# Earlier pre-forming of the second set's T1 weight sum in DRAM, split into copy and accumulate halves, with a shorter weight-split lead in the first FFN set

A Trainium2 kernel in raw Bass, reviewed for correctness before it was run.

## The reference

~~~python
import jax
import jax.numpy as jnp
from jax import lax
import numpy as np
D_MODEL = 1024
BATCH = 1
SEQ = 256
DEPTH = 1
ATTN_HEADS = 8
ATTN_HEAD_DIM = 64
ATTN_WIDTH = ATTN_HEADS * ATTN_HEAD_DIM
MOBA_BLOCK = 256
MOBA_TOP_K = 3
Q_BLOCK = 128
MLSTM_HEADS = 4
MLSTM_HEAD_DIM = 128
MLSTM_WIDTH = MLSTM_HEADS * MLSTM_HEAD_DIM
MLSTM_CHUNK = 128
CONV_WIDTH = 4
FFN_HIDDEN = -(-8 * D_MODEL // (3 * 256)) * 256
NORM_EPS = 1e-6
IN_SPLITS = (ATTN_WIDTH, ATTN_WIDTH, ATTN_WIDTH,
             MLSTM_WIDTH, MLSTM_WIDTH, MLSTM_WIDTH, MLSTM_WIDTH,
             MLSTM_HEADS, MLSTM_HEADS, D_MODEL, D_MODEL)
IN_WIDTH = sum(IN_SPLITS)
kernel_name = 'hybrid_moba_mlstm_swiglu'
def rms_norm(x, g):
    xf = x.astype(jnp.float32)
    y = xf * lax.rsqrt(jnp.mean(xf * xf, axis=-1, keepdims=True) + NORM_EPS)
    return (y * g.astype(jnp.float32)).astype(x.dtype)
def to_heads(t, n_heads):
    b, s, w = t.shape
    return t.reshape(b, s, n_heads, w // n_heads).transpose(0, 2, 1, 3)
def from_heads(t):
    b, h, s, d = t.shape
    return t.transpose(0, 2, 1, 3).reshape(b, s, h * d)
def causal_depthwise_conv(x, w):
    width = w.shape[0]
    s = x.shape[1]
    xp = jnp.pad(x, ((0, 0), (width - 1, 0), (0, 0)))
    y = xp[:, 0:s] * w[0]
    for j in range(1, width):
        y = y + xp[:, j:j + s] * w[j]
    return y
def moba_attention(q, k, v, slopes):
    b, h, s, d = q.shape
    n_blk = -(-s // MOBA_BLOCK)
    s_pad = n_blk * MOBA_BLOCK
    pad = ((0, 0), (0, 0), (0, s_pad - s), (0, 0))
    k_pad = jnp.pad(k, pad)
    v_pad = jnp.pad(v, pad)
    k_blk = k_pad.reshape(b, h, n_blk, MOBA_BLOCK, d)
    v_blk = v_pad.reshape(b, h, n_blk, MOBA_BLOCK, d)
    k_mean = jnp.mean(k_blk.astype(jnp.float32), axis=3)
    top_k = min(MOBA_TOP_K, n_blk)
    n_sel = top_k * MOBA_BLOCK
    n_q = s // Q_BLOCK
    q_chunks = jnp.moveaxis(q.reshape(b, h, n_q, Q_BLOCK, d), 2, 0)
    b_ix = jnp.arange(b)[:, None, None, None]
    h_ix = jnp.arange(h)[None, :, None, None]
    blk_ids = jnp.arange(n_blk)
    key_off = jnp.arange(MOBA_BLOCK)
    scale = d ** -0.5
    slope = slopes[None, :, None, None]
    def one_block(args):
        q_i, q_blk = args
        t = q_blk * Q_BLOCK + jnp.arange(Q_BLOCK)
        own = (q_blk * Q_BLOCK) // MOBA_BLOCK
        qf = q_i.astype(jnp.float32)
        gate = jnp.einsum('bhqd,bhnd->bhqn', qf, k_mean)
        gate = jnp.where(blk_ids < own, gate, -jnp.inf)
        _, idx = lax.top_k(gate, top_k)
        k_sel = k_blk[b_ix, h_ix, idx].reshape(b, h, Q_BLOCK, n_sel, d)
        v_sel = v_blk[b_ix, h_ix, idx].reshape(b, h, Q_BLOCK, n_sel, d)
        pos_sel = (idx[..., None] * MOBA_BLOCK + key_off).reshape(b, h, Q_BLOCK, n_sel)
        valid_sel = jnp.repeat(jnp.arange(top_k) < own, MOBA_BLOCK)
        s_sel = jnp.einsum('bhqd,bhqkd->bhqk', qf, k_sel.astype(jnp.float32)) * scale
        s_sel = s_sel - slope * (t[:, None] - pos_sel)
        s_sel = jnp.where(valid_sel, s_sel, -jnp.inf)
        k_own = lax.dynamic_slice_in_dim(k_pad, own * MOBA_BLOCK, MOBA_BLOCK, axis=2)
        v_own = lax.dynamic_slice_in_dim(v_pad, own * MOBA_BLOCK, MOBA_BLOCK, axis=2)
        pos_own = own * MOBA_BLOCK + key_off
        s_own = jnp.einsum('bhqd,bhkd->bhqk', qf, k_own.astype(jnp.float32)) * scale
        s_own = s_own - slope * (t[:, None] - pos_own[None, :])
        s_own = jnp.where(pos_own[None, :] <= t[:, None], s_own, -jnp.inf)
        p = jax.nn.softmax(jnp.concatenate([s_sel, s_own], axis=-1), axis=-1)
        o = (jnp.einsum('bhqk,bhqkd->bhqd', p[..., :n_sel], v_sel.astype(jnp.float32))
             + jnp.einsum('bhqk,bhkd->bhqd', p[..., n_sel:], v_own.astype(jnp.float32)))
        return o.astype(q.dtype)
    out = lax.map(one_block, (q_chunks, jnp.arange(n_q)))
    return jnp.moveaxis(out, 0, 2).reshape(b, h, s, d)
def mlstm_chunkwise(q, k, v, log_i, log_f):
    b, h, s, d = q.shape
    L = MLSTM_CHUNK
    nc = s // L
    def chunks(t):
        return jnp.moveaxis(t.reshape((b, h, nc, L) + t.shape[3:]), 2, 0)
    qf = q.astype(jnp.float32)
    kf = k.astype(jnp.float32) * (d ** -0.5)
    vf = v.astype(jnp.float32)
    bcum = jnp.moveaxis(jnp.cumsum(log_f.reshape(b, h, nc, L), axis=-1), 2, 0)
    causal = jnp.tril(jnp.ones((L, L), dtype=bool))
    def step(carry, xs):
        C, n, m = carry
        qc, kc, vc, ic, bc = xs
        dmat = bc[..., :, None] - bc[..., None, :] + ic[..., None, :]
        dmat = jnp.where(causal, dmat, -jnp.inf)
        inter = bc + m[..., None]
        m_t = jnp.maximum(inter, jnp.max(dmat, axis=-1))
        w_intra = jnp.exp(dmat - m_t[..., None])
        w_inter = jnp.exp(inter - m_t)
        sc = jnp.einsum('bhtd,bhsd->bhts', qc, kc) * w_intra
        num = (w_inter[..., None] * jnp.einsum('bhtd,bhde->bhte', qc, C)
               + jnp.einsum('bhts,bhse->bhte', sc, vc))
        den = w_inter * jnp.einsum('bhtd,bhd->bht', qc, n) + jnp.sum(sc, axis=-1)
        h_out = num / jnp.maximum(jnp.abs(den), jnp.exp(-m_t))[..., None]
        b_last = bc[..., -1]
        g = b_last[..., None] - bc + ic
        m_new = jnp.maximum(b_last + m, jnp.max(g, axis=-1))
        w_s = jnp.exp(g - m_new[..., None])
        decay = jnp.exp(b_last + m - m_new)
        C = decay[..., None, None] * C + jnp.einsum('bhs,bhsd,bhse->bhde', w_s, kc, vc)
        n = decay[..., None] * n + jnp.einsum('bhs,bhsd->bhd', w_s, kc)
        return (C, n, m_new), h_out
    init = (jnp.zeros((b, h, d, d), jnp.float32),
            jnp.zeros((b, h, d), jnp.float32),
            jnp.zeros((b, h), jnp.float32))
    _, hs = lax.scan(step, init, (chunks(qf), chunks(kf), chunks(vf), chunks(log_i), bcum))
    return jnp.moveaxis(hs, 0, 2).reshape(b, h, s, d)
def head_layer_norm(h, g):
    mu = jnp.mean(h, axis=-1, keepdims=True)
    var = jnp.mean(jnp.square(h - mu), axis=-1, keepdims=True)
    nh, dh = h.shape[1], h.shape[3]
    return (h - mu) * lax.rsqrt(var + NORM_EPS) * g.astype(jnp.float32).reshape(nh, dh)[None, :, None, :]
def setup_inputs(seed: int = 0) -> dict:
    key = jax.random.key(seed)
    ks = jax.random.split(key, 16)
    f32 = jnp.float32
    nrm = lambda k, shp: jax.random.normal(k, shp, f32)
    return {
        'x': nrm(ks[0], (BATCH, SEQ, D_MODEL)),
        'mix_norm_g': 1.0 + 0.02 * nrm(ks[1], (DEPTH, D_MODEL)),
        'w_in': nrm(ks[2], (DEPTH, D_MODEL, IN_WIDTH)) * D_MODEL ** -0.5,
        'conv_qk': nrm(ks[3], (DEPTH, CONV_WIDTH, 2 * MLSTM_WIDTH)) * CONV_WIDTH ** -0.5,
        'b_igate': 0.1 * nrm(ks[4], (DEPTH, MLSTM_HEADS)),
        'b_fgate': jnp.linspace(3.0, 6.0, MLSTM_HEADS, dtype=f32)[None, :] + 0.1 * nrm(ks[5], (DEPTH, MLSTM_HEADS)),
        'mlstm_norm_g': 1.0 + 0.02 * nrm(ks[6], (DEPTH, MLSTM_WIDTH)),
        'w_out_attn': nrm(ks[7], (DEPTH, ATTN_WIDTH, D_MODEL)) * ATTN_WIDTH ** -0.5,
        'w_out_mlstm': nrm(ks[8], (DEPTH, MLSTM_WIDTH, D_MODEL)) * MLSTM_WIDTH ** -0.5,
        'w_o': nrm(ks[9], (DEPTH, D_MODEL, D_MODEL)) * D_MODEL ** -0.5,
        'ffn_norm_g': 1.0 + 0.02 * nrm(ks[10], (DEPTH, D_MODEL)),
        'w_ffn_gate': nrm(ks[11], (DEPTH, D_MODEL, FFN_HIDDEN)) * D_MODEL ** -0.5,
        'w_ffn_up': nrm(ks[12], (DEPTH, D_MODEL, FFN_HIDDEN)) * D_MODEL ** -0.5,
        'w_ffn_down': nrm(ks[13], (DEPTH, FFN_HIDDEN, D_MODEL)) * FFN_HIDDEN ** -0.5,
        'final_norm_g': 1.0 + 0.02 * nrm(ks[14], (D_MODEL,)),
    }
def reference(x, mix_norm_g, w_in, conv_qk, b_igate, b_fgate, mlstm_norm_g,
              w_out_attn, w_out_mlstm, w_o, ffn_norm_g, w_ffn_gate, w_ffn_up,
              w_ffn_down, final_norm_g):
    f32 = jnp.float32
    slopes = jnp.exp2(-8.0 * jnp.arange(1, ATTN_HEADS + 1, dtype=f32) / ATTN_HEADS)
    split_points = np.cumsum(IN_SPLITS)[:-1].tolist()
    for layer in range(DEPTH):
        h = rms_norm(x, mix_norm_g[layer])
        proj = h @ w_in[layer]
        (q_a, k_a, v_a, q_m, k_m, v_m, o_m, i_m, f_m, g_a, g_m) = jnp.split(proj, split_points, axis=-1)
        y_a = from_heads(moba_attention(to_heads(q_a, ATTN_HEADS), to_heads(k_a, ATTN_HEADS),
                                        to_heads(v_a, ATTN_HEADS), slopes))
        qk_m = jax.nn.silu(causal_depthwise_conv(jnp.concatenate([q_m, k_m], axis=-1), conv_qk[layer]))
        q_m, k_m = jnp.split(qk_m, 2, axis=-1)
        log_i = (i_m.astype(f32) + b_igate[layer].astype(f32)).transpose(0, 2, 1)
        log_f = jax.nn.log_sigmoid(f_m.astype(f32) + b_fgate[layer].astype(f32)).transpose(0, 2, 1)
        h_m = mlstm_chunkwise(to_heads(q_m, MLSTM_HEADS), to_heads(k_m, MLSTM_HEADS),
                              to_heads(v_m, MLSTM_HEADS), log_i, log_f)
        h_m = h_m * jax.nn.sigmoid(to_heads(o_m, MLSTM_HEADS).astype(f32))
        y_m = from_heads(head_layer_norm(h_m, mlstm_norm_g[layer])).astype(x.dtype)
        merged = (jax.nn.sigmoid(g_a) * (y_a @ w_out_attn[layer])
                  + jax.nn.sigmoid(g_m) * (y_m @ w_out_mlstm[layer]))
        x = x + merged @ w_o[layer]
        h = rms_norm(x, ffn_norm_g[layer])
        x = x + (jax.nn.silu(h @ w_ffn_gate[layer]) * (h @ w_ffn_up[layer])) @ w_ffn_down[layer]
    return rms_norm(x, final_norm_g)
_drawn_inputs = setup_inputs
def setup_inputs(seed=0):
    import zlib
    import numpy as np
    out = dict(_drawn_inputs(seed))
    spreads = {}
    factors = {'mix_norm_g': 2.738,
     'b_igate': 64.0,
     'mlstm_norm_g': 5.43,
     'ffn_norm_g': 4.402,
     'final_norm_g': 8.265}
    for name, (base, spread) in spreads.items():
        noise = np.random.default_rng([zlib.crc32(name.encode()), seed]).standard_normal(out[name].shape)
        drawn = base * np.exp(spread * noise) if base else spread * noise
        out[name] = jnp.asarray(drawn.astype(out[name].dtype))
    for name, factor in factors.items():
        out[name] = (out[name] * factor).astype(out[name].dtype)
    return out
~~~

## The kernel before

This version passed the check below.

Parts that the change does not touch are left out, as marked.

~~~python
from contextlib import ExitStack
import concourse.bass as bass
from concourse import mybir
ALU = mybir.AluOpType
ACT = mybir.ActivationFunctionType
F32 = mybir.dt.float32
F32R = mybir.dt.float32r
BF16 = mybir.dt.bfloat16
P = 128
S = 256
T = S // P
D = 1024
KT = D // P
H_A, D_A = 8, 64
H_M, D_M = 4, 128
W_A, W_M = H_A * D_A, H_M * D_M
CONV = 4
F = 2816
EPS = 1e-6
MASKED = -1e30
LOWEST = -3.0e38
Q_A, K_A, V_A = 0, W_A, 2 * W_A
Q_M = 3 * W_A
K_M, V_M, O_M = Q_M + W_M, Q_M + 2 * W_M, Q_M + 3 * W_M
I_M = Q_M + 4 * W_M
G_A = I_M + 2 * H_M
G_M = G_A + D
CH = 2048
RAW = 3
RING = 6
BLOCKS = [Q_M, K_M, Q_A, K_A, V_A, V_M, O_M, G_A, G_A + 512]
FEATURE_MAJOR = 4
GATES = 7
NB = len(BLOCKS)
C_GM = 2 * NB
GM = {name: C_GM + n for n, name in enumerate(("B11", "T1", "T2", "B22", "T3", "B21", "T4"))}
C_OUT = C_GM + len(GM)
C_WO = C_OUT + 4
C_FFN = C_WO + 4
SETS = 5
PLAIN = 1
SUMS = ("T1", "T2", "T3", "T4")
AHEAD_FORMED = {("T1", 0): ("B12", "B11"), ("T3", 0): ("B22", "B12"), ("T2", 0): ("B22", ("T1", 0)), ("T4", 0): ("B21", ("T2", 0)), ("T1", 1): ("B12", "B11")}
STORED = {form: n for n, form in enumerate(AHEAD_FORMED)}
STEP = {("T1", 0): (6, 7), ("T3", 0): (14, 15), ("T2", 0): (16, 17), ("T4", 0): (18, 19), ("T1", 1): (24, 26)}
QUARTERS = tuple(slice(D // 4 * n, D // 4 * (n + 1)) for n in range(4))
HALVES = (slice(0, D // 2), slice(D // 2, D))
WARM = 23
AHEAD = 4
def slot_of(c):
    return c % RING
def places():
    names = [("NG", 0), ("NU", 0)]
    for p in range(SETS):
        before, after = ([], [("dN", 0)]) if p == 0 else ([("dA", p - 1)], [("dB", p - 1)])
        names += [("B11", p), ("T1", p), ("T2", p), ("B22", p)] + before + [("T3", p)]
        names += after + [("B21", p), ("T4", p)] if p + 1 < SETS else [("B21", p), ("T4", p)] + after
    names += [("dA", SETS - 1), ("dB", SETS - 1)]
    return {name: C_FFN + n for n, name in enumerate(names)}
AT = places()
C_SETS = C_FFN + 3
def lo_place(name, p):
    return 2 * AT[name, p]
def grown(name, p):
    return name == "T4" and 0 < p < SETS - 1
SUMMED = [(name, p) for p in range(SETS) for name in SUMS if not grown(name, p) and (name, p) not in STORED]
def sum_count(name, p):
    return SUMMED.index((name, p)) + 1
def sums_ahead(name, p):
    sums = {"T1": ("T1", "T2"), "T2": ("T3",), "B21": ("T4",)}.get(name, ())
    return [part for part in sums if (part, p) in SUMMED]
FORM = {c: form for form, c in AT.items()}
def early():
    where, value = {}, [0] * RAW
    def place(c, buf, freed):
        value[buf] += 1
        where[c] = (buf, 16 * value[buf], freed)
    for c in range(C_GM):
        place(c, c % RAW, max(c - RAW + 1, 0))
    place(GM["B11"], 0, C_GM - 2)
    place(GM["B22"], 1, C_GM - 1)
    place(GM["B21"], 2, C_GM)
    order = (1, 0, 2)
    for n, name in enumerate(("B22", "T3", "B21")):
        place(C_OUT + n, order[n], GM[name] + 1)
    for c in range(C_OUT + RAW, C_SETS):
        place(c, order[(c - C_OUT) % RAW], c - RAW + 1)
    return where
EARLY = early()
def landings():
    last = [max(c for c in EARLY if EARLY[c][0] == r) for r in range(RAW)]
    free = [(2 * c, "lo", c + 1) for c in last] + [(2 * C_FFN + 3, "normed", 4), (2 * C_FFN - 9, "num", H_M)]
    value = [EARLY[c][1] // 16 for c in last] + [0, 0]
    where = {}
    def place(name, p, use):
        buf = min(range(RAW + 2), key=lambda n: free[n][0])
        value[buf] += 1
        where[name, p] = (buf, 16 * value[buf], *free[buf][1:])
        free[buf] = lo_place(use, p), "lo", AT[use, p] + 1
    for c in range(C_SETS, C_FFN + len(AT)):
        name, p = FORM[c]
        if name == "B11":
            place("B11", p, "T3")
            place("T1" if ("T1", p) in STORED else "B12", p, "T1")
            place("B22", p, "B22")
        elif (name, p) == ("T1", 0):
            place("T1", p, "T1")
            place("B22", p, "B22")
        elif name not in SUMS + ("B22",) or (name, p) in (("T3", 0), ("T4", 0)):
            place(name, p, name)
    buf = min(range(RAW + 2), key=lambda n: free[n][0])
    return where, (buf, *free[buf][1:])
LANDED, GAIN = landings()
LEAD = 5
def split_to(c):
    if c < AT["NU", 0]:
        return C_SETS + 1
    ahead = LEAD - 1 if c <= AT["B11", 0] else LEAD
    return min(max(c + ahead, split_to(c - 1)), C_FFN + len(AT) - 1)
def split_behind(c):
    before = c - 2 if FORM[c][0] == "NU" else c - 1
    return range(split_to(before) + 1, split_to(c) + 1)
def set_column(p):
    return 256 * PLAIN + 512 * p
def plain_column(n):
    return 256 * n
def build(nc, x, mix_norm_g, w_in, conv_qk, b_igate, b_fgate, mlstm_norm_g, w_out_attn,
          w_out_mlstm, w_o, ffn_norm_g, w_ffn_gate, w_ffn_up, w_ffn_down, final_norm_g, out):
    x_d = x[0].rearrange("(t p) n -> p t n", p=P)
    out_d = out[0].rearrange("(t p) n -> p t n", p=P)
    w_in_k = w_in[0].rearrange("(k p) n -> p k n", p=P)
    wo_k = w_o[0].rearrange("(k p) n -> p k n", p=P)
    woa_k = w_out_attn[0].rearrange("(k p) n -> p k n", p=P)
    wom_k = w_out_mlstm[0].rearrange("(k p) n -> p k n", p=P)
    gate_k = w_ffn_gate[0].rearrange("(k p) n -> p k n", p=P)
    up_k = w_ffn_up[0].rearrange("(k p) n -> p k n", p=P)
    down_k = w_ffn_down[0].rearrange("(k p) n -> p k n", p=P)
    formed = nc.dram_tensor("formed", (len(STORED), P, CH), F32, kind="Internal").ap()
    with ExitStack() as ctx:
        def sb(name, shape, dt=F32):
            return ctx.enter_context(nc.sbuf_tensor(name, shape, dt))
        def sem(name):
            return ctx.enter_context(nc.semaphore(name))
        w_raw = sb("w_raw", [P, RAW, CH])
        w_hi = sb("w_hi", [P, RING, CH], F32R)
        w_lo = sb("w_lo", [P, RING, CH], F32R)
        hT = sb("hT", [P, KT, 2, S], F32R)
        hT_hi, hT_lo = hT[:, :, 0, :], hT[:, :, 1, :]
        at_yT_hi = nc.sbuf_base
        yT_hi = sb("yT_hi", [P, 8, S], F32R)
        at_yT_lo = nc.sbuf_base
# ... lines 152 to 228 left out
        pp = ctx.enter_context(nc.psum_tensor("pp", [P, 4, 512], F32))
        pa = ctx.enter_context(nc.psum_tensor("pa", [P, 4, 512], F32))
# ... lines 231 to 246 left out
        def early_raw(c):
            if c in (GM["T1"], GM["T2"], GM["T4"]):
                return region_b[:, :]
            return w_raw[:, EARLY[GM["B11"] if c == GM["T3"] else c][0], :]
        def form_raw(name, p):
            if name == "T2" or name == "T4" and p:
                return x_sb[:, :]
            if name in SUMS and (name, p) not in STORED:
                name = {"T1": "B12", "T3": "B11"}[name]
            return raw_of(LANDED[name, p][0])
        def plain_banks(n):
            return (pp if n == 1 else pa)[:, 2:4, :]
        def plain_columns(n, name):
            first = slot_of(AT["NG", n]) < slot_of(AT["NU", n])
            return slice(0, 256) if first == (name == "NG") else slice(256, 512)
        def plain_yT(n):
            return 4 + 2 * (n % 2)
# ... lines 264 to 285 left out
        hi_ready = sem("hi_ready")
        lo_ready = sem("lo_ready")
        chunk_used = sem("chunk_used")
        ones_set = sem("ones_set")
# ... lines 290 to 387 left out
        t2_loaded = sem("t2_loaded")
        formed_copied = sem("formed_copied")
        formed_grown = sem("formed_grown")
        part_kept = sem("part_kept")
# ... lines 392 to 410 left out
        def chunk_source(c):
# ... lines 412 to 421 left out
            if c < C_FFN:
                h, n = divmod(c - C_WO, 2)
                return wo_k[:, 4 * h:4 * h + 4, 512 * n:512 * (n + 1)]
            return ffn_source(*FORM[c])
        def gm_source(name):
            h, n = int(name[1]) - 1, int(name[2]) - 1
            return w_in_k[:, 4 * h:4 * h + 4, G_M + 512 * n:G_M + 512 * (n + 1)]
        def ffn_source(name, p):
            if name in ("B11", "B12", "B21", "B22"):
                half = slice(0, 4) if name in ("B11", "B12") else slice(4, 8)
                return (gate_k if name in ("B11", "B21") else up_k)[:, half, set_column(p):set_column(p) + 512]
            if (name, p) in STORED:
                return formed[STORED[name, p]].rearrange("p (k n) -> p k n", k=4)
            if name in ("NG", "NU"):
                return (gate_k if name == "NG" else up_k)[:, :, plain_column(p):plain_column(p) + 256]
# ... lines 437 to 441 left out
        def _(sp):
            def load(c, src):
                buf, _, freed = EARLY[c]
                if freed:
                    sp.wait_ge(lo_ready, freed)
                if c == RAW:
                    sp.wait_ge(first_half_lo, 1)
# ... lines 449 to 455 left out
            for c in EARLY:
                load(c, chunk_source(c))
                if c == GM["B11"]:
                    sp.wait_ge(scores_done, H_A)
                    sp.dma_start(as_source(region_b[:, :], gm_source("B12")), gm_source("B12")).then_inc(gm_loaded, 16)
                if c == 1:
                    with nc.allow_non_contiguous_dma(reason="four biases"):
# ... lines 463 to 466 left out
                if c == C_WO + 3:
                    sp.wait_ge(lo_ready, GM["T4"] + 1)
                    sp.dma_start(x2_t, x_d).then_inc(x_reloaded, 16)
                    sp.wait_ge(pv_done, H_A // 2)
                    sp.dma_start(gain_ffn, ffn_norm_g[0:1, :].to_broadcast([P, D])).then_inc(gain_loaded, 16)
            for (name, p), (buf, value, freed, count) in LANDED.items():
                src = ffn_source(name, p)
                if (name, p) in STORED:
                    sp.wait_ge(formed_grown, 16 * (STORED[name, p] + 1))
                sp.wait_ge({"lo": lo_ready, "sum": w_summed, "normed": normed, "num": num_done}[freed], count)
                sp.dma_start(as_source(raw_of(buf), src), src).then_inc(chunk_loaded[buf], 16)
                if (name, p) == ("B22", 0):
                    src = ffn_source("T2", 0)
                    sp.wait_ge(formed_grown, 16 * (STORED["T2", 0] + 1))
                    sp.wait_ge(turned, 16)
                    sp.dma_start(as_source(x_sb[:, :], src), src).then_inc(t2_loaded, 16)
            sp.wait_ge({"lo": lo_ready, "sum": w_summed}[GAIN[1]], GAIN[2])
            sp.dma_start(gain_fin, final_norm_g.rearrange("(a n) -> a n", a=1).to_broadcast([P, D])
                         ).then_inc(gain_fin_loaded, 16)
# ... lines 486 to 488 left out
            sp.wait_ge(stored, 16 * 4)
        @block.gpsimd
        def _(pool):
            steps = [0]
            def link(ins):
                steps[0] += 1
                ins.then_inc(pool_step, 1)
                pool.wait_ge(pool_step, steps[0])
            def rsqrt(n):
                pool.wait_ge(sumsq_done, 2 * n - 3)
                link(nc.gpsimd.tensor_scalar(meansq[:, n:n + 1], sumsq[:, 2 * n:2 * n + 1], EPS, None, ALU.add))
                pool.wait_ge(sumsq_done, 2 * n - 2)
                link(nc.gpsimd.tensor_tensor(meansq[:, n:n + 1], meansq[:, n:n + 1],
                                             sumsq[:, 2 * n + 1:2 * n + 2], ALU.add))
                nc.gpsimd.tensor_tensor(rstd[:, n:n + 1], meansq[:, n:n + 1], minus_half[:, 0:1],
                                        ALU.pow).then_inc(rstd_done, 1)
            nc.gpsimd.memset(minus_half[:, :], -0.5).then_inc(squares_warm, 1)
            link(nc.gpsimd.memset(ident[:, :], 0.0))
            nc.gpsimd.affine_select(out=ident[:, :], in_=ident[:, :], compare_op=ALU.not_equal, fill=1.0,
                                    base=0, pattern=[[-1, P]], channel_multiplier=1).then_inc(ident_set, 1)
            nc.gpsimd.memset(wif_pad, 0.0).then_inc(wif_zeroed, 1)
            for t in range(T):
                pool.wait_ge(meansq_set, t + 1)
                nc.gpsimd.tensor_tensor(rstd[:, t:t + 1], meansq[:, t:t + 1], minus_half[:, 0:1],
                                        ALU.pow).then_inc(rstd_done, 1)
            pool.wait_ge(hT_lo_set, 4)
            nc.gpsimd.memset(row_one, 1.0).then_inc(ones_set, 1)
            link(nc.gpsimd.memset(sel, 0.0))
            link(nc.gpsimd.affine_select(out=sel.rearrange("p (h n) -> p h n", h=H_M),
                                    in_=sel.rearrange("p (h n) -> p h n", h=H_M),
                                    compare_op=ALU.not_equal, fill=-1.0, base=0,
                                    pattern=[[-1, H_M], [0, P]], channel_multiplier=1))
            nc.gpsimd.affine_select(out=sel.rearrange("p (h n) -> p h n", h=H_M),
                                    in_=sel.rearrange("p (h n) -> p h n", h=H_M),
                                    compare_op=ALU.not_equal, fill=-1.0, base=-32,
                                    pattern=[[-1, H_M], [0, P]], channel_multiplier=1).then_inc(sel_set, 1)
            link(nc.gpsimd.iota(dist[:, 0:128], pattern=[[1, 128]], base=0, channel_multiplier=-1,
                                allow_small_or_imprecise_dtypes=True))
            link(nc.gpsimd.iota(dist[:, 128:384], pattern=[[1, 256]], base=-128, channel_multiplier=-1,
                                allow_small_or_imprecise_dtypes=True))
            for h in range(H_A):
                slope = 2.0 ** (-8.0 * (h + 1) / H_A)
                ins = nc.gpsimd.tensor_scalar(alibi[:, h, :], dist, slope * D_A ** 0.5, None, ALU.mult)
            link(ins)
            for lo in (0, 256):
                part = alibi[:, :, lo:lo + 128]
                nc.gpsimd.affine_select(out=part, in_=part, compare_op=ALU.is_ge, fill=MASKED, base=0,
                                        pattern=[[0, H_A], [-1, 128]], channel_multiplier=1
                                        ).then_inc(alibi_set, 1)
            def form(name, p):
                (first, second), n = AHEAD_FORMED[name, p], STORED[name, p]
                dst = formed[n].rearrange("p (k n) -> p k n", k=4)
                copy_from, grow_from = STEP[name, p]
                pool.wait_ge(lo_ready, copy_from)
                nc.gpsimd.dma_start(dst, ffn_source(first, p)).then_inc(formed_copied, 16)
                src = ffn_source(second, p) if isinstance(second, str) else ffn_source(*second)
                pool.wait_ge(lo_ready, grow_from)
                pool.wait_ge(formed_copied, 16 * (n + 1))
                if not isinstance(second, str):
                    pool.wait_ge(formed_grown, 16 * (STORED[second] + 1))
                nc.gpsimd.dma_start(dst.rearrange("p k n -> k p n"), src.rearrange("p k n -> k p n"), accum_op=ALU.add
                                    ).then_inc(formed_grown, 16)
            form("T1", 0)
            pool.wait_ge(w_exp_done, 2 * H_M)
            for lo in (0, 256):
                part = wm[:, :, lo:lo + 128]
                nc.gpsimd.affine_select(out=part, in_=part, compare_op=ALU.is_ge, fill=0.0, base=0,
                                        pattern=[[0, H_M], [1, 128]], channel_multiplier=-1
                                        ).then_inc(w_masked, 1)
            form("T3", 0)
            form("T2", 0)
            form("T4", 0)
            pool.wait_ge(lo_ready, GM["T2"] + 1)
            pool.wait_ge(gm_summed, 3)
            src = gm_source("B21")
            nc.gpsimd.dma_start(as_source(region_b[:, :], src), src, accum_op=ALU.add).then_inc(gm_grown, 16)
            pool.wait_ge(var_set, H_M)
            link(nc.gpsimd.tensor_scalar(lnv[:, :], mv[:, :, 1], EPS, None, ALU.add))
            nc.gpsimd.tensor_tensor(lnr[:, :], lnv[:, :], minus_half[:, :], ALU.pow).then_inc(lnr_set, 1)
            form("T1", 1)
            rsqrt(2)
            pool.wait_ge(meansq_set, T + 1)
            nc.gpsimd.tensor_tensor(rstd[:, 3:4], meansq[:, 3:4], minus_half[:, 0:1], ALU.pow).then_inc(rstd_done, 1)
            def out_rsqrt(t):
                pool.wait_ge(x3_meansq_set[t], 1)
                nc.gpsimd.tensor_tensor(rstd[:, 4 + t:5 + t], meansq[:, 4 + t:5 + t], minus_half[:, 0:1],
                                        ALU.pow).then_inc(rstd_done, 1)
            for p in range(1, SETS - 1):
                pool.wait_ge(lo_ready, AT["T2", p] + 1)
                pool.wait_ge(w_summed, sum_count("T3", p))
                src = ffn_source("B21", p)
                nc.gpsimd.dma_start(as_source(x_sb[:, :], src), src, accum_op=ALU.add).then_inc(w_grown, 16)
            pool.wait_ge(gain_fin_loaded, 16)
            out_rsqrt(0)
            pool.wait_ge(x3_done[2], 1)
            nc.gpsimd.tensor_tensor(nb_t[:, 1, QUARTERS[0]], x2_t[:, 1, QUARTERS[0]], gain_fin[:, QUARTERS[0]], ALU.mult
                                    ).then_inc(gained[2], 1)
            out_rsqrt(1)
        @block.scalar
        def _(act):
            def split_hi(c):
                if c in EARLY:
                    act.wait_ge(chunk_loaded[EARLY[c][0]], EARLY[c][1])
                elif c == GM["T4"]:
                    act.wait_ge(gm_grown, 16)
                else:
                    act.wait_ge(gm_summed, {GM["T1"]: 1, GM["T2"]: 2, GM["T3"]: 3}[c])
                if c >= RING:
                    act.wait_ge(chunk_used, c - RING + 1)
                nc.scalar.activation(w_hi[:, slot_of(c), :], early_raw(c), ACT.Copy).then_inc(hi_ready, 1)
            def square(n, h, wait, value):
                act.wait_ge(wait, value)
                if n > 2 or h:
# ... lines 602 to 625 left out
            def copy_rest(c):
# ... lines 627 to 629 left out
                nc.scalar.activation(qk_a[:, ft:ft + 2, :], pp[:, 2 * h:2 * h + 2, S:2 * S], ACT.Copy
                                     ).then_inc(qk_rest, 1)
            def read_block(b, dst, func):
                for t in range(T):
                    if t == 0:
                        act.wait_ge(tile0_done, b - FEATURE_MAJOR + 1)
                    else:
                        act.wait_ge(chunk_used, 2 * b + 2)
                    nc.scalar.activation(dst(t), pp[:, 2 * (b % 2) + t, :], func).then_inc(proj_free[b % 2], 1)
            def read_gate(b):
                n = b - GATES
# ... lines 641 to 791 left out
            split_hi(C_OUT)
            act.wait_ge(chunk_used, GM["B22"] + 1)
            act.wait_ge(gm_third_lo, 1)
            ya_hi_second()
# ... lines 796 to 799 left out
            gm_gate(gm11, 3)
            act.wait_ge(chunk_used, GM["T4"] + 1)
            nc.scalar.activation(gm21, pp[:, 2, :], ACT.Sigmoid).then_inc(gm_done, 1)
            split_hi(C_OUT + 3)
# ... lines 804 to 841 left out
            def plain_gate(n):
                act.wait_ge(chunk_used, AT["NU", n] + 1)
                nc.scalar.activation(hid_n[:, :].rearrange("p (t n) -> p t n", t=T),
                                     plain_banks(n)[:, :, plain_columns(n, "NG")], ACT.Silu).then_inc(plain_silu, 1)
# ... lines 846 to 855 left out
            def keep(part, bank, name, p):
                act.wait_ge(chunk_used, AT[name, p] + 1)
                nc.scalar.activation(part, pa[:, bank, :], ACT.Copy).then_inc(part_kept, 1)
            nc.scalar.activation(sum4, pa[:, 0, :], ACT.Copy)
# ... lines 860 to 865 left out
            for c in range(C_FFN + 1, C_FFN + len(AT)):
# ... lines 867 to 894 left out
                elif name == "T4":
                    act.wait_ge(chunk_used, AT["B21", p] + 1)
                    nc.scalar.activation(gate0_of(p), pa[:, 1 - own_bank(p), :], ACT.Silu).then_inc(set_silu, 1)
                    act.wait_ge(chunk_used, c + 1)
# ... lines 899 to 927 left out
        def _(dve):
# ... lines 929 to 933 left out
            def split_lo(c):
                dve.wait_ge(hi_ready, c + 1)
                nc.vector.tensor_tensor(w_lo[:, slot_of(c), :], early_raw(c),
                                        w_hi[:, slot_of(c), :].bitcast(F32), ALU.subtract).then_inc(lo_ready, 1)
            def turn_lo(e, t, banks):
                for b, bank in enumerate(banks):
# ... lines 940 to 1023 left out
            def gm_sum(name):
                part = early_raw(GM["B11"])
                if name == "T1":
                    dve.wait_ge(chunk_loaded[EARLY[GM["B11"]][0]], EARLY[GM["B11"]][1])
                    dve.wait_ge(gm_loaded, 16)
                    ins = nc.vector.tensor_tensor(region_b[:, :], part, region_b[:, :], ALU.add)
                elif name == "T2":
                    dve.wait_ge(chunk_loaded[EARLY[GM["B22"]][0]], EARLY[GM["B22"]][1])
                    dve.wait_ge(lo_ready, GM["T1"] + 1)
                    ins = nc.vector.tensor_tensor(region_b[:, :], early_raw(GM["B22"]), region_b[:, :], ALU.add)
                else:
                    dve.wait_ge(gm_summed, 2)
                    dve.wait_ge(lo_ready, GM["B11"] + 1)
                    ins = nc.vector.tensor_tensor(part, region_b[:, :], part, ALU.subtract)
                ins.then_inc(gm_summed, 1)
# ... lines 1039 to 1142 left out
            nc.vector.tensor_tensor(w_lo[:, 0, CH // 2:CH], w_raw[:, 0, CH // 2:CH],
                                    w_hi[:, 0, CH // 2:CH].bitcast(F32), ALU.subtract).then_inc(lo_ready, 1)
            dve.wait_ge(wif_loaded, 16)
            dve.wait_ge(wif_zeroed, 1)
# ... lines 1147 to 1159 left out
            for c in range(C_GM):
# ... lines 1161 to 1230 left out
                if c == 15:
                    prob_scale(2)
                    prob_scale(3)
                    gm_sum("T1")
                if c == 16:
                    gm_sum("T2")
                    gm_sum("T3")
                split_lo(c + AHEAD)
                if c == 3:
# ... lines 1240 to 1249 left out
                elif c == 7:
                    qk_sum(7)
            def gm_join(part, first, second, op, c, kept):
                dve.wait_ge(chunk_used, c + 1)
                dve.wait_ge(gm_kept, kept)
                nc.vector.tensor_tensor(part, first, second, op).then_inc(gm_added, 1)
            split_lo(GM["T3"])
            dve.wait_ge(third_hi_set, 1)
            nc.vector.tensor_tensor(third[1], s_d.rearrange("p (k n) -> p k n", k=4), third[0].bitcast(F32),
                                    ALU.subtract).then_inc(gm_third_lo, 1)
            for h in range(H_M):
                head_out(h)
            split_lo(GM["B21"])
            split_lo(GM["T4"])
            for h in range(2):
                head_stats(h)
            gm_join(gm12, pp[:, 3, :], gm12, ALU.subtract, GM["B22"], 3)
            head_stats(2)
            gm_join(gm22, gm22, pp[:, 2, :], ALU.subtract, GM["T3"], 2)
            ya_lo_second()
            head_stats(3)
            split_lo(C_OUT)
            gm_join(gm11, pp[:, 0, :], gm11, ALU.add, GM["B21"], 1)
            split_lo(C_OUT + 1)
            dve.wait_ge(lnr_set, 1)
# ... lines 1275 to 1319 left out
            dve.wait_ge(x2_rest_square, 1)
            dve.wait_ge(sumsq_done, 4)
            nc.vector.scalar_tensor_tensor(out=meansq[:, 3:4], in0=sumsq[:, 7:8], scalar=EPS, in1=meansq[:, 3:4],
                                           op0=ALU.add, op1=ALU.add).then_inc(meansq_set, 1)
            def form_sum(name, p):
                first = {"T1": "B11", "T2": "B22", "T3": "B11", "T4": "B21"}[name]
                dve.wait_ge(chunk_loaded[LANDED[first, p][0]], LANDED[first, p][1])
                part = raw_of(LANDED[first, p][0])
                if name == "T1":
                    dve.wait_ge(chunk_loaded[LANDED["B12", p][0]], LANDED["B12", p][1])
                    nc.vector.tensor_tensor(form_raw(name, p), part, form_raw(name, p), ALU.add).then_inc(w_summed, 1)
                elif name == "T2":
                    if ("T1", p) in STORED:
                        dve.wait_ge(chunk_loaded[LANDED["T1", p][0]], LANDED["T1", p][1])
                    else:
                        dve.wait_ge(w_summed, sum_count("T1", p))
                    dve.wait_ge(lo_ready, AT["T4" if p > 1 else "T2", p - 1] + 1)
                    nc.vector.tensor_tensor(form_raw(name, p), part, form_raw("T1", p), ALU.add).then_inc(w_summed, 1)
                elif name == "T3":
                    dve.wait_ge(w_summed, sum_count("T2", p))
                    dve.wait_ge(lo_ready, AT["B11", p] + 1)
                    nc.vector.tensor_tensor(form_raw(name, p), x_sb[:, :], part, ALU.subtract).then_inc(w_summed, 1)
                else:
                    dve.wait_ge(w_summed, sum_count("T3", p))
                    dve.wait_ge(lo_ready, AT["T2", p] + 1)
                    nc.vector.tensor_tensor(form_raw(name, p), part, x_sb[:, :], ALU.add).then_inc(w_summed, 1)
            def form_lo(c):
                for name in sums_ahead(*FORM[c]):
                    form_sum(name, FORM[c][1])
                dve.wait_ge(hi_ready, c + 1)
                nc.vector.tensor_tensor(w_lo[:, slot_of(c), :], form_raw(*FORM[c]),
                                        w_hi[:, slot_of(c), :].bitcast(F32), ALU.subtract).then_inc(lo_ready, 1)
            norm(3, gain_ffn)
            form_lo(C_SETS)
            turn_lo(7, 1, (pp[:, 0, :], pp[:, 1, :]))
            dve.wait_ge(h_copied, 1)
            nc.vector.tensor_tensor(sum1, pp[:, 0, :], sum2, ALU.subtract).then_inc(h_summed, 1)
            nc.vector.tensor_tensor(sum3, sum4, pp[:, 0, :], ALU.subtract).then_inc(h_summed, 1)
            dve.wait_ge(h_summed, 1)
            nc.vector.tensor_tensor(sum2, sum1, sum4, ALU.subtract).then_inc(h_summed, 1)
            dve.wait_ge(h_summed, 3)
            nc.vector.tensor_tensor(sum4, pa[:, 1, :], sum2, ALU.add).then_inc(h_summed, 1)
            def plain_product(n):
                dve.wait_ge(plain_silu, n + 1)
                hid = hid_n[:, :].rearrange("p (t n) -> p t n", t=T)
                nc.vector.tensor_tensor(hid, plain_banks(n)[:, :, plain_columns(n, "NU")], hid, ALU.mult).then_inc(plain_prod, 1)
            def plain_lo(n):
                dve.wait_ge(plain_hi_set, n + 1)
                f = plain_yT(n)
                nc.vector.tensor_tensor(yT_lo[:, f:f + 2, :], pa[:, 3, :].rearrange("p (f n) -> p f n", f=2),
                                        yT_hi[:, f:f + 2, :].bitcast(F32), ALU.subtract).then_inc(plain_lo_set, 1)
            def set_lo(p):
                dve.wait_ge(set_hi_set, p + 1)
                f = set_yT(p)
                nc.vector.tensor_tensor(yT_lo[:, f:f + 4, :], pa[:, 2:4, :].rearrange("p b (f n) -> p (b f) n", f=2),
                                        yT_hi[:, f:f + 4, :].bitcast(F32), ALU.subtract).then_inc(set_lo_set, 1)
            def join(part, first, second, op, c, kept):
                dve.wait_ge(chunk_used, c + 1)
                dve.wait_ge(part_kept, kept)
                nc.vector.tensor_tensor(part, first, second, op).then_inc(part_added, 1)
            dve.wait_ge(hS_hi_set, 1)
            nc.vector.tensor_tensor(hS[:, 1, :, :].rearrange("p f n -> p (f n)"), region_a[:, 0:1536],
                                    hS[:, 0, :, :].rearrange("p f n -> p (f n)").bitcast(F32),
                                    ALU.subtract).then_inc(hS_lo_set, 1)
            form_lo(C_SETS + 1)
            for c in range(C_FFN + 1, C_FFN + len(AT)):
                name, p = FORM[c]
                if name == "NG":
                    continue
                if name == "NU":
                    plain_product(p)
                    dve.wait_ge(third_hi_set, 2)
                    nc.vector.tensor_tensor(third[1], sum3.rearrange("p (k n) -> p k n", k=4),
                                            third[0].bitcast(F32), ALU.subtract).then_inc(third_lo_set, 1)
                elif name == "T1":
                    if p == 0:
                        plain_lo(0)
                    else:
                        set_lo(p - 1)
                elif name == "B22":
                    join(up0, pa[:, 1 - own_bank(p), :], up0, ALU.subtract, c, 3 * p + 3)
                elif name == "T3":
                    join(up1, up1, pa[:, own_bank(p), :], ALU.subtract, c, 3 * p + 2)
                elif name == "T4":
                    dve.wait_ge(set_silu, 2 * p + 1)
                    dve.wait_ge(part_added, 2 * p + 1)
# ... lines 1406 to 1409 left out
                for n in split_behind(c):
                    form_lo(n)
            set_lo(SETS - 1)
            dve.wait_ge(gain_fin_loaded, 16)
# ... lines 1414 to 1446 left out
        def _(pe):
# ... lines 1448 to 1587 left out
            for c in range(C_GM):
                b, h = divmod(c, 2)
                if c >= 2:
                    pe.wait_ge(lo_ready, c + 1)
                if c < 2:
                    for k in range(4 * c, 4 * c + 4):
# ... lines 1594 to 1606 left out
                    for k in range(4 * c, 4 * c + 4):
                        if k == 0:
                            pe.wait_ge(first_half_lo, 1)
                        elif k in (2, 4):
                            pe.wait_ge(lo_ready, c + 1)
                        ins = all_tiles(c, w_lo, hT_hi, k)
                    ins.then_inc(chunk_used, 1)
# ... lines 1614 to 1663 left out
            def gm_product(name, bank, a_hi, a_lo, start):
                c = GM[name]
                s = slot_of(c)
                pe.wait_ge(lo_ready, c + 1)
                o = pp[:, bank, :]
                for k in range(4):
# ... lines 1670 to 1700 left out
            for m, t in ((0, 0), (0, 1), (1, 0), (1, 1)):
# ... lines 1702 to 1711 left out
                for n in range(2):
                    c = C_OUT + 2 * m + n
                    pe.wait_ge(lo_ready, c + 1)
                    for k in range(4):
                        ins = token_product((pa, pp)[t][:, 2 * n + m, :], yT_hi, yT_lo, 4 * m + k, t,
# ... lines 1717 to 1720 left out
            for t in range(T):
                for h in range(2):
# ... lines 1723 to 1725 left out
                    for n in range(2):
                        c = C_WO + 2 * h + n
                        if t == 0 and h == 1 and n == 1:
                            turn_merged(1, (pp[:, 0, :], pp[:, 1, :]))
                        pe.wait_ge(lo_ready, c + 1)
                        for k in range(4):
                            ins = token_product((pa, pp)[t][:, 2 + n, :], hT_hi, hT_lo, 4 * h + k, t,
# ... lines 1733 to 1738 left out
            def plain(n, t):
# ... lines 1740 to 1744 left out
                elif t == 1 and n > 1:
                    pe.wait_ge(plain_lo_set, n)
                pe.wait_ge(lo_ready, c + 2)
                o = plain_banks(n)[:, t, :]
                for k in range(KT):
# ... lines 1750 to 1771 left out
            def down(name, p, tiles=(0, 1)):
# ... lines 1773 to 1776 left out
                else:
                    pe.wait_ge(set_lo_set, p + 1)
                pe.wait_ge(lo_ready, c + 1)
                for t in tiles:
                    for k in range(2):
# ... lines 1782 to 1787 left out
            def product(name, p, bank, a_hi, a_lo, start):
                c = AT[name, p]
                s = slot_of(c)
                pe.wait_ge(lo_ready, c + 1)
                o = pa[:, bank, :]
                for k in range(4):
# ... lines 1794 to 1840 left out
            c = AT["dB", SETS - 1]
            pe.wait_ge(lo_ready, c + 1)
            for t in range(T):
                for o, start, cols in ((pp[:, 2 * t, :], False, HALVES[0]), (pp[:, 2 * t + 1, :], False, HALVES[1])
# ... lines 1845 to 1852 left out
_INS = ['x', 'mix_norm_g', 'w_in', 'conv_qk', 'b_igate', 'b_fgate', 'mlstm_norm_g', 'w_out_attn',
        'w_out_mlstm', 'w_o', 'ffn_norm_g', 'w_ffn_gate', 'w_ffn_up', 'w_ffn_down', 'final_norm_g']
def kernel(**inputs):
# ... lines 1856 to 1860 left out
    for name in _INS:
        a = np.ascontiguousarray(inputs[name])
        arrays[f"in_{name}"] = a
        args.append(nc.dram_tensor(f"in_{name}", a.shape, mybir.dt.from_np(a.dtype), kind="ExternalInput").ap())
    args.append(nc.dram_tensor("out_x", (1, S, D), F32, kind="ExternalOutput").ap())
# ... lines 1866 to 1868 left out
~~~

## The change

The kernel builds some Winograd weight sums ahead of time in the internal DRAM tensor `formed`, using a copy DMA followed by an accumulating DMA on the GpSimd queue. The change moves ("T1", 1) from late in the kernel to just after the mLSTM mask. It splits `form` into `form_copy` and `form_grow` so that the copies of ("T1", 1) and ("T3", 0) are issued back to back. On the vector engine, `form_lo(C_SETS)` moves behind the activation sums, and `split_to` runs fewer chunks ahead through the first set, so that urgent joins are not queued behind weight splits.

~~~diff
--- before.py
+++ after.py
@@ -39,11 +39,11 @@
 C_FFN = C_WO + 4
 SETS = 5
 PLAIN = 1
 SUMS = ("T1", "T2", "T3", "T4")
-AHEAD_FORMED = {("T1", 0): ("B12", "B11"), ("T3", 0): ("B22", "B12"), ("T2", 0): ("B22", ("T1", 0)), ("T4", 0): ("B21", ("T2", 0)), ("T1", 1): ("B12", "B11")}
+AHEAD_FORMED = {("T1", 0): ("B12", "B11"), ("T1", 1): ("B12", "B11"), ("T3", 0): ("B22", "B12"), ("T2", 0): ("B22", ("T1", 0)), ("T4", 0): ("B21", ("T2", 0))}
 STORED = {form: n for n, form in enumerate(AHEAD_FORMED)}
-STEP = {("T1", 0): (6, 7), ("T3", 0): (14, 15), ("T2", 0): (16, 17), ("T4", 0): (18, 19), ("T1", 1): (24, 26)}
+STEP = {("T1", 0): (5, 6), ("T1", 1): (6, 7), ("T3", 0): (14, 15), ("T2", 0): (16, 17), ("T4", 0): (18, 19)}
 QUARTERS = tuple(slice(D // 4 * n, D // 4 * (n + 1)) for n in range(4))
 HALVES = (slice(0, D // 2), slice(D // 2, D))
 WARM = 23
 AHEAD = 4
@@ -114,9 +114,9 @@
 LEAD = 5
 def split_to(c):
     if c < AT["NU", 0]:
         return C_SETS + 1
-    ahead = LEAD - 1 if c <= AT["B11", 0] else LEAD
+    ahead = LEAD - 1 if c <= AT["B11", 0] else LEAD - 2 if c < AT["T4", 0] else LEAD - 1
     return min(max(c + ahead, split_to(c - 1)), C_FFN + len(AT) - 1)
 def split_behind(c):
     before = c - 2 if FORM[c][0] == "NU" else c - 1
     return range(split_to(before) + 1, split_to(c) + 1)
@@ -534,39 +534,45 @@
                 part = alibi[:, :, lo:lo + 128]
                 nc.gpsimd.affine_select(out=part, in_=part, compare_op=ALU.is_ge, fill=MASKED, base=0,
                                         pattern=[[0, H_A], [-1, 128]], channel_multiplier=1
                                         ).then_inc(alibi_set, 1)
-            def form(name, p):
-                (first, second), n = AHEAD_FORMED[name, p], STORED[name, p]
+            def form_copy(name, p):
+                dst = formed[STORED[name, p]].rearrange("p (k n) -> p k n", k=4)
+                pool.wait_ge(lo_ready, STEP[name, p][0])
+                nc.gpsimd.dma_start(dst, ffn_source(AHEAD_FORMED[name, p][0], p)).then_inc(formed_copied, 16)
+            def form_grow(name, p):
+                second, n = AHEAD_FORMED[name, p][1], STORED[name, p]
                 dst = formed[n].rearrange("p (k n) -> p k n", k=4)
-                copy_from, grow_from = STEP[name, p]
-                pool.wait_ge(lo_ready, copy_from)
-                nc.gpsimd.dma_start(dst, ffn_source(first, p)).then_inc(formed_copied, 16)
                 src = ffn_source(second, p) if isinstance(second, str) else ffn_source(*second)
-                pool.wait_ge(lo_ready, grow_from)
+                pool.wait_ge(lo_ready, STEP[name, p][1])
                 pool.wait_ge(formed_copied, 16 * (n + 1))
                 if not isinstance(second, str):
                     pool.wait_ge(formed_grown, 16 * (STORED[second] + 1))
                 nc.gpsimd.dma_start(dst.rearrange("p k n -> k p n"), src.rearrange("p k n -> k p n"), accum_op=ALU.add
                                     ).then_inc(formed_grown, 16)
-            form("T1", 0)
+            form_copy("T1", 0)
+            form_grow("T1", 0)
             pool.wait_ge(w_exp_done, 2 * H_M)
             for lo in (0, 256):
                 part = wm[:, :, lo:lo + 128]
                 nc.gpsimd.affine_select(out=part, in_=part, compare_op=ALU.is_ge, fill=0.0, base=0,
                                         pattern=[[0, H_M], [1, 128]], channel_multiplier=-1
                                         ).then_inc(w_masked, 1)
-            form("T3", 0)
-            form("T2", 0)
-            form("T4", 0)
+            form_copy("T1", 1)
+            form_copy("T3", 0)
+            form_grow("T1", 1)
+            form_grow("T3", 0)
+            form_copy("T2", 0)
+            form_grow("T2", 0)
+            form_copy("T4", 0)
+            form_grow("T4", 0)
             pool.wait_ge(lo_ready, GM["T2"] + 1)
             pool.wait_ge(gm_summed, 3)
             src = gm_source("B21")
             nc.gpsimd.dma_start(as_source(region_b[:, :], src), src, accum_op=ALU.add).then_inc(gm_grown, 16)
             pool.wait_ge(var_set, H_M)
             link(nc.gpsimd.tensor_scalar(lnv[:, :], mv[:, :, 1], EPS, None, ALU.add))
             nc.gpsimd.tensor_tensor(lnr[:, :], lnv[:, :], minus_half[:, :], ALU.pow).then_inc(lnr_set, 1)
-            form("T1", 1)
             rsqrt(2)
             pool.wait_ge(meansq_set, T + 1)
             nc.gpsimd.tensor_tensor(rstd[:, 3:4], meansq[:, 3:4], minus_half[:, 0:1], ALU.pow).then_inc(rstd_done, 1)
             def out_rsqrt(t):
@@ -1349,17 +1355,17 @@
                 dve.wait_ge(hi_ready, c + 1)
                 nc.vector.tensor_tensor(w_lo[:, slot_of(c), :], form_raw(*FORM[c]),
                                         w_hi[:, slot_of(c), :].bitcast(F32), ALU.subtract).then_inc(lo_ready, 1)
             norm(3, gain_ffn)
-            form_lo(C_SETS)
             turn_lo(7, 1, (pp[:, 0, :], pp[:, 1, :]))
             dve.wait_ge(h_copied, 1)
             nc.vector.tensor_tensor(sum1, pp[:, 0, :], sum2, ALU.subtract).then_inc(h_summed, 1)
             nc.vector.tensor_tensor(sum3, sum4, pp[:, 0, :], ALU.subtract).then_inc(h_summed, 1)
             dve.wait_ge(h_summed, 1)
             nc.vector.tensor_tensor(sum2, sum1, sum4, ALU.subtract).then_inc(h_summed, 1)
             dve.wait_ge(h_summed, 3)
             nc.vector.tensor_tensor(sum4, pa[:, 1, :], sum2, ALU.add).then_inc(h_summed, 1)
+            form_lo(C_SETS)
             def plain_product(n):
                 dve.wait_ge(plain_silu, n + 1)
                 hid = hid_n[:, :].rearrange("p (t n) -> p t n", t=T)
                 nc.vector.tensor_tensor(hid, plain_banks(n)[:, :, plain_columns(n, "NU")], hid, ALU.mult).then_inc(plain_prod, 1)
~~~

## The check

The check is the build for the chip, then a run in the instruction-level simulator with its race detector on. The run must end, and the outputs must be finite and agree with the reference within bounds. The ways it can end:

A. it passes
B. a data race: two accesses to the same memory (SBUF, PSUM or DRAM) that nothing orders, a PSUM bank conflict among them
C. a semaphore race: a wait that different increments can meet, or an increment or clear that is not ordered with a wait and can change what the wait sees
D. deadlock or hang: instructions wait on each other for ever, whether the build finds the cycle, the simulator stops, or the run times out
E. NaN or inf turns up in an output or on the way
F. wrong values: finite, but they differ from the reference by more than the check allows
G. a read of memory that was never written or still holds another tile's data, or an access out of bounds
H. the build refuses the kernel: no space, an operand or instruction that the hardware rules do not allow, or a check of the builder such as low-precision accumulation
I. the chip stops the program with an error

## The review, before the run

**Shared semaphore `formed_copied` (least trusted).**
- `STORED` is now T1,0=0; T1,1=1; T3,0=2; T2,0=3; T4,0=4. Copies are issued in that order and so are grows, so the targets `16 * (n + 1)` are 16, 32, 48, 64, 80 for both semaphores.
- The new element is `form_copy("T1", 1)` then `form_copy("T3", 0)` with no wait on `formed_copied` between them. `form_grow("T1", 1)` then waits for 32 while both copies may be in flight.
- The Trainium skill's DMA page warns that two DMAs in flight on one semaphore can meet an early threshold with a mixture of engine completions. On silicon this is a real weakness.
- The passing version already shared `formed_grown` among several grows. The grows of T1,0 and T3,0 were both issued with no wait on `formed_grown` between them, and T2,0's grow then waited only for 16.
- Both DMAs use the common GpSimd queue, and no wait on `formed_grown` stood between those two increments. A check that refused same-queue increments should have refused that version too. If queue order is credited, 32 means T1,0 and T1,1, which is what the grow needs.

**Other waits on the formed sums.**
- T2,0's grow waits for copies ≥ 64 and grown ≥ 16, and T1,0 is the first grow.
- T4,0's grow waits for grown ≥ 64, which includes T2,0.
- SP waits for `16 * (STORED[name, p] + 1)` before each landing, and the new indices follow the issue order. The copy and grow sources are input weights, or `formed[0]` and `formed[3]` after their grows.

**Landing buffers.** `landings()`, `SUMMED` and `sum_count` test membership in `STORED`, never order, so buffers and free counts are unchanged. T1,0 still lands in buffer 4, B22,0 in 2, T3,0 in 1, dN in 3, B21,0 in 0 and T4,0 in 4 after `lo_ready` 37.

**Pool order.** The largest `lo_ready` target among the forms is now 19, ahead of the wait for 21 (`GM["T2"] + 1`). The mask is still issued before T3,0, and the work moved in front of `gm_grown` waits only on DMAs and on early splits. No cycle appears.

**`split_to` coverage.** AT gives NU=34, B11,0=35, T1,0=36, T4,0=42.
- New values: 34→38, 35→39, 36→39, 37→40, 38→41, 39→42, 40→43, 41→44, 42→46, 43→47, and so on to 76→80.
- `split_behind(36)` is empty and `split_behind(42)` is {45, 46}. Chunks 36 and 37 are explicit, so every chunk through 80 is split exactly once.

**Deadlock from the shorter lead.**
- Entering step c, chunks through at least c+2 are split, and the visible joins wait only for `chunk_used` c+1 and for `part_kept`.
- `set_lo(0)` at step 44 has splits through 47 behind it, and dA0, which consumes that result, is chunk 47. The transposes must come before it.
- `plain_lo(0)` at step 36 still has splits through 39.
- SP landings wait on lower `lo_ready` values, as before.

**Ring reuse and lost transitive order.** Splitting chunk n still requires `chunk_used` ≥ n−5, with six slots. A shorter lead makes the splits wait for less PE progress, but the visible joins wait on `chunk_used` c+1 explicitly, which is stronger. PE's own waits on `lo_ready` now imply later vector-engine progress, not earlier. Scalar-engine lines are omitted and were not verified; the assumption is that they use the same `split_behind`.

**Moved `form_lo(C_SETS)`.** `lo_ready` 37 now follows `turn_lo(7, 1, ...)` and the four sums. The sums keep their `h_copied` and `h_summed` waits. The plain products need only `lo_ready` 35, so no visible producer of the sums waits for 37. SP's T4,0 load and the T1,0 product are merely later.

**Numerics and layout.** Operands, dtypes, access patterns and sum order are unchanged. `formed[n]` is fully copied before it is accumulated into.

Chances: A 68%, B 8%, C 13%, D 6%, E 0.5%, F 2%, G 1%, H 1%, I 0.5%.
Forecast: A.

## The result

The version failed with a semaphore race.

~~~text
SemaphoreRace: Pool (I-270) waits for semaphore $225 formed_copied >= 32, which can be met by Pool (I-265) (incremented it to 32) and also by Pool (I-267) (incremented it to 48): on hardware the wait may pass after either.
~~~

## The repair

A later version passed the same check. Against the failing version:

~~~diff
--- before.py
+++ after.py
@@ -539,33 +539,33 @@
                 dst = formed[STORED[name, p]].rearrange("p (k n) -> p k n", k=4)
                 pool.wait_ge(lo_ready, STEP[name, p][0])
                 nc.gpsimd.dma_start(dst, ffn_source(AHEAD_FORMED[name, p][0], p)).then_inc(formed_copied, 16)
             def form_grow(name, p):
                 second, n = AHEAD_FORMED[name, p][1], STORED[name, p]
                 dst = formed[n].rearrange("p (k n) -> p k n", k=4)
                 src = ffn_source(second, p) if isinstance(second, str) else ffn_source(*second)
                 pool.wait_ge(lo_ready, STEP[name, p][1])
                 pool.wait_ge(formed_copied, 16 * (n + 1))
-                if not isinstance(second, str):
-                    pool.wait_ge(formed_grown, 16 * (STORED[second] + 1))
+                if n:
+                    pool.wait_ge(formed_grown, 16 * n)
                 nc.gpsimd.dma_start(dst.rearrange("p k n -> k p n"), src.rearrange("p k n -> k p n"), accum_op=ALU.add
                                     ).then_inc(formed_grown, 16)
             form_copy("T1", 0)
             form_grow("T1", 0)
             pool.wait_ge(w_exp_done, 2 * H_M)
             for lo in (0, 256):
                 part = wm[:, :, lo:lo + 128]
                 nc.gpsimd.affine_select(out=part, in_=part, compare_op=ALU.is_ge, fill=0.0, base=0,
                                         pattern=[[0, H_M], [1, 128]], channel_multiplier=-1
                                         ).then_inc(w_masked, 1)
             form_copy("T1", 1)
+            form_grow("T1", 1)
             form_copy("T3", 0)
-            form_grow("T1", 1)
             form_grow("T3", 0)
             form_copy("T2", 0)
             form_grow("T2", 0)
             form_copy("T4", 0)
             form_grow("T4", 0)
             pool.wait_ge(lo_ready, GM["T2"] + 1)
             pool.wait_ge(gm_summed, 3)
             src = gm_source("B21")
             nc.gpsimd.dma_start(as_source(region_b[:, :], src), src, accum_op=ALU.add).then_inc(gm_grown, 16)
~~~

## Which parts matter

Each of these was run through the same check:

- only the part of the repair at lines 548 to 549 (from `if not isinstance(second, str):`) of the failing version: failed with a semaphore race, as before
- only the part of the repair at lines 561 to 562 (from `form_copy("T3", 0)`) of the failing version: passed the check

## Why

The fault lies in the new issue order on the Pool queue:

`form_copy("T1", 1)`
`form_copy("T3", 0)`
`form_grow("T1", 1)`

Every `form_copy` ends in `.then_inc(formed_copied, 16)`. `form_grow` waits with `pool.wait_ge(formed_copied, 16 * (n + 1))`.

The arithmetic follows from `STORED`, where T1,0 is 0, T1,1 is 1 and T3,0 is 2. `form_grow("T1", 0)` waits for 16 before anything else is copied, so the semaphore stands at 16 when the pair begins. The T1,1 copy takes it to 32 and the T3,0 copy takes it to 48. The T1,1 grow then waits for 32.

These values identify the instructions in the message. I-265, which "incremented it to 32", is the T1,1 copy. I-267, to 48, is the T3,0 copy. I-270 is the wait inside `form_grow("T1", 1)`. Between the two copies the Pool waits only on `lo_ready`, which says nothing about the first copy's completion. Both increments can therefore be outstanding when the wait for 32 is reached.

The earlier version did not have this on `formed_copied`. Its `form` issued one copy and waited for that copy's own value before it returned, so at most one copy increment was ever in flight. Splitting `form` in two made the overlap possible, and the new call order used it.

The repair has two parts. The reorder, which puts `form_grow("T1", 1)` before `form_copy("T3", 0)`, passed the check alone. With it, the increment to 48 is not issued until the wait for 32 has passed, so only the T1,1 copy can meet that wait. This cures the reported race on `formed_copied`: completion now orders the two copies. Its price is the overlap of those two copies.

The other part replaces `if not isinstance(second, str):` with `if n:` and waits for `16 * n` on `formed_grown`. Alone it failed as before, because it leaves the copies where they were. It does not remove the reported fault. What it does is make each grow wait for the grow before it, so that every `formed_grown` threshold stands for all earlier grows. Without it, T2,0's grow waits for 16 on `formed_grown`, with the grows of T1,0, T1,1 and T3,0 all issued before it.

The changed `split_to`, the new `STEP` values, the reordered `AHEAD_FORMED` and the moved `form_lo(C_SETS)` all stay in the passing version. The order of `AHEAD_FORMED` sets the values 32 and 48, but none of these changes had to be undone to cure the fault.

The version before the change, and the version with the reorder alone, both issue grows with no wait on `formed_grown` between them, and both passed. In both, a copy issued behind the earlier grow on the same queue is waited for before the next grow is issued; no such wait stands between the T1,1 and T3,0 copies of the failing version. A separate semaphore for each copy would keep the overlap of the copies and give each wait a single source (not run).

## On a chip

Yes, it could do harm: the Trainium skill's "DMA: Bandwidth & Descriptors" says that when two DMAs in flight share a semaphore, early engine completions of the later one can fill the count for the earlier. The wait for 32 could then pass before all of B12 has landed in `formed[1]`, and the accumulate could add to stale bytes or have its result overwritten by the late copy, giving a wrong T1 sum without an error. This rests on that page and the code; no chip run is shown.

## The review in hindsight

The review found the exact place, named it least trusted, and stated the mechanism with the right numbers, but gave C 13% and forecast A.

The step that went wrong is "A check that refused same-queue increments should have refused that version too. If queue order is credited, 32 means T1,0 and T1,1". It took a pass with no wait on `formed_grown` between two grows as grounds to expect that the checker would accept the overlap on `formed_copied` too. That was assumed, not established: one accepted case does not show the rule by which it was accepted.

The comparison that mattered was `formed_copied` before and after. In the old `form`, `pool.wait_ge(formed_copied, 16 * (n + 1))` stood between one copy and the next, so the passing version gave no evidence about two copy increments in flight. In the new order 48 can be issued before the wait for 32, and no line orders the first copy's completion before the second's issue. That is a wait that two increments can meet, and the DMA page that the review cited also says that sharing one queue does not order completion.

The work on landing buffers, `split_to` and the moved `form_lo` agrees with the repair, which keeps those changes.

## What to carry to other kernels

When a helper that issues a DMA and waits for it is split so that two DMAs can be issued before the first wait, list the semaphore values that can be outstanding at each wait. If a later increment can be in flight together with one that a wait still needs, treat that wait as having two sources, even when both DMAs come from one queue. Put the earlier wait before the later DMA, as the repair does; the DMA page's own rule is one semaphore per in-flight slot. A pass with what looks like a similar overlap on another semaphore does not clear the new one.
